# A change to a kernel

A Trainium2 kernel in Tile for eight cores. Each change is traced through the code before it is run; then its result is given, and at the end why.

## The inputs

From the reference program:

~~~python
D_MODEL = 1024
BATCH = 1
SEQ = 1024
DEPTH = 1
A_HEADS = 4
A_HEAD_DIM = 64
A_WIDTH = A_HEADS * A_HEAD_DIM
IDX_HEADS = 4
IDX_DIM = 64
TOPK_MAX = 256
B_GROUPS = 4
B_WIDTH = 256
B_GROUP_DIM = B_WIDTH // B_GROUPS
CHUNK = 128
C_HEADS = 4
C_HEAD_DIM = 32
C_V_DIM = 2 * C_HEAD_DIM
C_WIDTH = C_HEADS * C_V_DIM
N_BRANCH = 3
D_FF = 4 * D_MODEL
Q_BLOCK = 128
EPS = 1e-6
NEG = -1e30
IN_SIZES = (
    A_WIDTH, A_WIDTH, A_WIDTH,
    IDX_HEADS * IDX_DIM, IDX_DIM, IDX_HEADS,
    2 * B_WIDTH,
    C_HEADS * 2 * C_HEAD_DIM,
    C_HEADS * 2 * C_HEAD_DIM,
    C_WIDTH,
    N_BRANCH * D_MODEL,
)
N_IN = sum(IN_SIZES)
kernel_name = "hybrid_dsa_gmlp_diffattn_gated"
_first_inputs = setup_float32
_narrow_inputs = setup_float32
~~~

The reference program's inputs, by name, type and shape, before any split over the cores:

~~~text
x: bfloat16 [1, 1024, 1024]
attn_norm_g: bfloat16 [1, 1024]
w_in: bfloat16 [1, 1024, 5444]
idx_k_norm_g: bfloat16 [1, 64]
idx_k_norm_b: bfloat16 [1, 64]
sgu_norm_g: bfloat16 [1, 256]
sgu_norm_b: bfloat16 [1, 256]
sgu_w_s: bfloat16 [1, 4, 128, 128]
sgu_b_s: bfloat16 [1, 4, 128]
diff_lambda: bfloat16 [1, 4, 32]
diff_subln_g: bfloat16 [1, 64]
w_branch_a: bfloat16 [1, 256, 1024]
w_branch_b: bfloat16 [1, 256, 1024]
w_branch_c: bfloat16 [1, 256, 1024]
w_out: bfloat16 [1, 1024, 1024]
mlp_norm_g: bfloat16 [1, 1024]
w_ff1: bfloat16 [1, 1024, 4096]
w_ff2: bfloat16 [1, 4096, 1024]
final_norm_g: bfloat16 [1024]
~~~

## The kernel

This version passes the check below.

~~~python
import math
import numpy as np
import ml_dtypes
import concourse.bass as bass
import concourse.tile as tile
from concourse import mybir
from concourse.libnrt import PhysicalAddress, get_dma_mask_from_physical, logical_to_physical_core_id
from concourse.masks import make_identity
F32 = mybir.dt.float32
F16 = mybir.dt.float16
BF = mybir.dt.bfloat16
I16 = mybir.dt.int16
AF = mybir.ActivationFunctionType
OP = mybir.AluOpType
AX = mybir.AxisListType
ALL = [list(range(8))]
EPS = 1e-6
NEGV = -(2.0 ** 100)
UT, UK = 2.0 ** 60, 2.0 ** 80
def input_shard_spec():
    return {
        "x": (None, ("core_a", "core_b", "hbm"), None),
        "w_ff1": (None, None, "hbm"),
        "w_ff2": (None, None, "hbm"),
        "final_norm_g": ("hbm",),
    }
def kernel(tc, ins, outs):
    nc = tc.nc
    V, A, G, PE, SY = nc.vector, nc.scalar, nc.gpsimd, nc.tensor, nc.sync
    pos = np.arange(1024)
    cap_t = np.where(pos[None, :] <= pos[:, None], 16256.0, -16256.0)
    cap_d = nc.inline_tensor(cap_t.astype(ml_dtypes.bfloat16), name="cap_tbl")
    p = np.arange(128)
    tri_t = np.concatenate([np.where(p[None, :] <= p[:, None], 0.0, NEGV), np.where(p[None, :] >= p[:, None], 0.0, NEGV)], axis=1)
    tri_d = nc.inline_tensor(tri_t.astype(ml_dtypes.bfloat16), name="tri_tbl")
    from contextlib import ExitStack
    es = ExitStack()
    cp = es.enter_context(tc.tile_pool(name="cp", bufs=1))
    wp = es.enter_context(tc.tile_pool(name="wp", bufs=12))
    sp = es.enter_context(tc.tile_pool(name="sp", bufs=3))
    st = es.enter_context(tc.tile_pool(name="st", bufs=4))
    ps = es.enter_context(tc.psum_pool(name="ps", bufs=2))
    def after(ld, target):
        tc.add_manual_dep(ld.ins, target.ins.name, mybir.DependencyInfo(mybir.DependencyClass.Sync, mybir.DependencyReason.DATA), reason="order of loads")
    w_in = ins["w_in"][0]
    loads = []
    def ld(dst, src):
        i = SY.dma_start(out=dst, in_=src)
        loads.append(i)
        return i
    def throttle(n):
        if len(loads) > n:
            after(loads[-1], loads[-1 - n])
    def wt():
        return wp.tile([128, 8, 512], BF, name="w", tag="w")
    def wcols(t, o, a, b):
        return ld(t[:, :, o:o + b - a], w_in[:, a:b].rearrange("(k p) n -> p k n", p=128))
    xt = cp.tile([128, 1024], BF, name="xt")
    ld(xt[:], ins["x"][0])
    g12 = cp.tile([16, 128], BF, name="g12")
    ld(g12[0:8, :], ins["attn_norm_g"][0].rearrange("(k p) -> k p", p=128))
    ld(g12[8:16, :], ins["mlp_norm_g"][0].rearrange("(k p) -> k p", p=128))
    w_idx = wt()
    wcols(w_idx, 0, 768, 1092)
    w_qk = wt()
    wcols(w_qk, 0, 1604, 2116)
    kgb = cp.tile([128, 2], BF, name="kgb")
    for i in range(2):
        ld(kgb[64 * i:64 * i + 64, 0:1], ins["idx_k_norm_g"].rearrange("a d -> d a"))
        ld(kgb[64 * i:64 * i + 64, 1:2], ins["idx_k_norm_b"].rearrange("a d -> d a"))
    w_cv = wt()
    wcols(w_cv, 0, 2116, 2372)
    pid = SY.partition_id()
    tri = cp.tile([128, 2, 128], BF, name="tri")
    ld(tri[:], tri_d[:].rearrange("p (a b) -> p a b", a=2))
    wsg = cp.tile([128, 4, 128], BF, name="wsg")
    ld(wsg[:], ins["sgu_w_s"][0].rearrange("g t s -> t g s"))
    cap = sp.tile([128, 1024], BF, name="cap", tag="capeqn", bufs=1)
    ika = cp.tile([128, 8, 128], F16, name="ika")
    cr = cp.tile([128, 8, 128], F16, name="cr")
    yr = cp.tile([128, 8, 64], F16, name="yr")
    kva = sp.tile([128, 8, 520], F16, name="kva", tag="kva", bufs=1)
    hTa = [wp.tile([128, 8, 4, 128], F16, name="w", tag="w") for _ in range(2)]
    gs = wp.tile([128, 8, 3, 128], F16, name="w", tag="w")
    gt = cp.tile([128, 8, 384], F16, name="gt")
    gtb = gt[:].rearrange("p r (c t) -> p (r c) t", c=3)
    es.enter_context(tc.manual_schedule(engines={mybir.EngineType.PE, mybir.EngineType.Activation, mybir.EngineType.DVE, mybir.EngineType.Pool, mybir.EngineType.SP}))
    ecc = ExitStack()
    cc = ecc.enter_context(tc.collective(replica_groups=ALL, shared_outs=[ika[:], cr[:], yr[:], kva[:], hTa[0][:], hTa[1][:], gt[:]], sems=7))
    warm = cp.tile([128, 512], BF, name="warm")
    V.memset(warm[:], 0.5)
    kqT = cp.tile([128, 2, 8, 128], F16, name="kqT")
    qT = cp.tile([128, 4, 128], F16, name="qT")
    mpad = cp.tile([128, 8, 34], F16, name="mpad")
    G.memset(mpad[:], 0.0)
    G.memset(gs[:, 0, 0, 0:2], 0.0)
    wa0 = st.tile([128, 1], F32, name="wa0")
    A.activation(wa0[:], warm[:, 0:1], AF.Square)
    mhalf = cp.tile([128, 4], F32, name="mhalf")
    G.memset(mhalf[:], -0.5)
    idb = cp.tile([128, 128], BF, name="idb")
    make_identity(nc, idb[:])
    idf = cp.tile([128, 128], F16, name="idf")
    make_identity(nc, idf[:])
    ones = cp.tile([128, 1024], BF, name="ones")
    vaug = cp.tile([128, 8, 65], F16, name="vaug")
    kvm = cp.tile([128, 520], F16, name="kvm")
    def warmup(n, tag="O"):
        pw = ps.tile([128, 512], F32, name="pw", tag=tag)
        for _ in range(n):
            PE.matmul(pw[:], warm[:, 0:128], warm[:], start=True, stop=True)
    warmup(6)
    def rstd_of(ss, n, mul):
        m = st.tile([128, n], F32, name="rs_m", tag=f"rs_m{n}")
        V.tensor_scalar(m[:], ss, mul, EPS, OP.mult, OP.add)
        r = st.tile([128, n], F32, name="rs_r", tag=f"rs_r{n}")
        G.tensor_tensor(r[:], m[:], mhalf[:, 0:n], OP.pow)
        return r
    def rstd_two(s):
        m = st.tile([128, 1], F32, name="rs_m", tag="rs_m1")
        V.tensor_scalar(m[:], s[:, 0:1], s[:, 1:2], EPS, OP.add, OP.add)
        r = st.tile([128, 1], F32, name="rs_r", tag="rs_r1")
        G.tensor_tensor(r[:], m[:], mhalf[:, 0:1], OP.pow)
        return r
    def transpose4(src, ident, dt):
        t = ps.tile([128, 4, 128], dt, name="tp", tag="T")
        for k in range(4):
            PE.transpose(t[:, k, :], src[:, k * 128:(k + 1) * 128], ident[:])
        return t
    def bcast(ap, shape):
        return ap.to_broadcast(shape)
    j1 = sp.tile([128, 1024], BF, name="j1", tag="junk", bufs=1)
    s1 = st.tile([128, 2], F32, name="s1")
    A.activation(j1[:, 0:512], xt[:, 0:512], AF.Square, scale=1.0 / 32, accum_out=s1[:, 0:1])
    V.scalar_tensor_tensor(j1[:, 512:1024], xt[:, 512:1024], 1.0 / 1024, xt[:, 512:1024], OP.mult, OP.mult, accum_out=s1[:, 1:2])
    r1 = rstd_two(s1)
    tg = ps.tile([128, 16], BF, name="tg", tag="T")
    PE.transpose(tg[:], g12[:], idb[0:16, 0:16])
    gT = cp.tile([128, 16], F32, name="gT")
    A.copy(gT[:], tg[:])
    warmup(3)
    xh = sp.tile([128, 1024], F16, name="xh", tag="junk", bufs=1)
    V.tensor_scalar(xh[:], xt[:], r1[:], None, OP.mult)
    hT = cp.tile([128, 8, 128], F16, name="hT")
    th = [ps.tile([128, 5, 128], F16, name="th", tag="T") for _ in range(2)]
    for k in (5, 6, 7):
        PE.transpose(th[1][:, k - 5, :], xh[:, k * 128:(k + 1) * 128], idf[:])
    for k in range(5):
        PE.transpose(th[0][:, k, :], xh[:, k * 128:(k + 1) * 128], idf[:])
    for k in (5, 6, 7):
        A.activation(hT[:, k, :], th[1][:, k - 5, :], AF.Copy, scale=gT[:, k:k + 1])
    for a, b in ((0, 3), (3, 5)):
        V.tensor_tensor(hT[:, a:b, :], th[0][:, a:b, :], bcast(gT[:, a:b].unsqueeze(2), [128, b - a, 128]), OP.mult)
    pik = ps.tile([128, 512], F32, name="pik", tag="O")
    for k in range(8):
        PE.matmul(pik[:, 0:68], hT[:, k, :], w_idx[:, k, 256:324], start=(k == 0), stop=(k == 7))
    bst = st.tile([128, 6], F32, name="bst")
    V.bn_stats(bst[:], pik[:, 0:64])
    mv = st.tile([128, 2], F32, name="mv")
    V.bn_aggr(mv[:], bst[:])
    rk = rstd_of(mv[:, 1:2], 1, 1.0)
    piq = ps.tile([128, 512], F32, name="piq", tag="O")
    for c in range(2):
        for k in range(8):
            PE.matmul(piq[:, c * 128:c * 128 + 128], w_idx[:, k, c * 128:c * 128 + 128], hT[:, k, :], start=(k == 0), stop=(k == 7))
    qiT = cp.tile([128, 2, 128], F16, name="qiT")
    A.activation(qiT[:].rearrange("p c t -> p (c t)"), piq[:, 0:256], AF.Copy, scale=2.0 ** -6)
    kn = sp.tile([128, 2, 64], F16, name="kn", bufs=1)
    i_kn = V.tensor_scalar(kn[:], bcast(pik[:, 0:64].unsqueeze(1), [128, 2, 64]), mv[:, 0:1], rk[:], OP.subtract, OP.mult)
    tk = ps.tile([128, 128], F16, name="tk", tag="T")
    PE.transpose(tk[:], kn[:].rearrange("p a d -> p (a d)"), idf[:])
    pc = ps.tile([128, 512], F32, name="pc", tag="O")
    for k in range(8):
        PE.matmul(pc[:], hT[:, k, :], w_qk[:, k, :], start=(k == 0), stop=(k == 7))
    ikm = cp.tile([128, 128], F16, name="ikm")
    i_ikm = V.tensor_scalar(ikm[:], tk[:], kgb[:, 0:1], kgb[:, 1:2], OP.mult, OP.add)
    inc = cc.remote_dma_broadcast_einops(ika[:], ikm[:], remote_sem=cc.sems[0], repeat="R p f -> S p R f")
    cc.wait_inc(cc.sems[0], inc, acquire=[ika[:]])
    G.memset(kqT[:], 0.0)
    G.memset(kqT[32:34, 1, :, :], 256.0)
    G.memset(qT[:], 0.0)
    wi = cp.tile([128, 4], F32, name="wi")
    V.tensor_copy(wi[:], pik[:, 64:68])
    wa_ = st.tile([128, 1], F32, name="wa_")
    V.tensor_reduce(wa_[:], wi[:], AX.X, OP.max, apply_absolute_value=True)
    V.tensor_scalar(wa_[:], wa_[:], 1e-30, None, OP.max)
    wr_ = st.tile([128, 1], F32, name="wr_")
    V.reciprocal(wr_[:], wa_[:])
    V.tensor_scalar(wi[:], wi[:], wr_[:], None, OP.mult)
    dw = cp.tile([128, 4, 128], F16, name="dw")
    for h in range(4):
        i_dw = V.tensor_scalar(dw[:, h, :], idf[:], wi[:, h:h + 1], None, OP.mult)
    am2_ = st.tile([128, 2], F32, name="am2_")
    def dots(dst, h, n):
        b0 = 64 * (h % 2)
        PE.matmul(dst, qiT[b0:b0 + 64, h // 2, :], ika[b0:b0 + 64, 4 * n:4 * n + 4, :].rearrange("p r t -> p (r t)"), start=True, stop=True)
    rl = [[sp.tile([128, 2, 512], F16, name="rl", bufs=4) for _ in range(2)] for _ in range(2)]
    def wsum(n):
        psc = ps.tile([128, 512], F32, name="psc", tag="O")
        for h in range(4):
            PE.matmul(psc[:], dw[:, h, :], rl[n][h // 2][:, h % 2, :], start=(h == 0), stop=(h == 3))
        return psc
    pd = [ps.tile([128, 2, 512], F32, name="pd", tag="S") for _ in range(2)]
    for hp in range(2):
        for j in range(2):
            dots(pd[hp][:, j, :], 2 * hp + j, 0)
    pdt = [ps.tile([128, 512], F32, name="pdt", tag="T") for _ in range(2)]
    for j in range(2):
        dots(pdt[j][:], j, 1)
    i_r = A.activation(rl[0][1][:], pd[1][:], AF.Relu)
    A.activation(rl[1][0][:, 0, :], pdt[0][:], AF.Relu)
    pcv = ps.tile([128, 512], F32, name="pcv", tag="O")
    for k in range(8):
        PE.matmul(pcv[:, 0:256], hT[:, k, :], w_cv[:, k, 0:256], start=(k == 0), stop=(k == 7))
    cs = cp.tile([128, 8, 128], F16, name="cs")
    V.tensor_copy(cs[:, :, 0:32], pc[:, 0:256].rearrange("p (m d) -> p m d", m=8))
    V.tensor_copy(cs[:, :, 32:64], pc[:, 256:512].rearrange("p (m d) -> p m d", m=8))
    for c in range(2):
        i_cs = A.copy(cs[:, c:8:2, 64:128], pcv[:, 0:256].rearrange("p (m d) -> p m d", m=4))
    inc = cc.remote_dma_broadcast_einops(cr[:], cs[:], remote_sem=cc.sems[1], rearrange="R P S F -> S P R F")
    cc.wait_inc(cc.sems[1], inc, acquire=[cr[:]])
    w_uv = wt()
    after(ld(w_uv[:, 0:4, :], w_in[0:512, 1092:1604].rearrange("(k p) n -> p k n", p=128)), i_ikm)
    after(ld(cap[:], cap_d[bass.ds(pid * 128, 128), :]), i_ikm)
    uv2 = ld(w_uv[:, 4:8, :], w_in[512:1024, 1092:1604].rearrange("(k p) n -> p k n", p=128))
    after(uv2, i_dw)
    fgr = cp.tile([1, 512], BF, name="fgr")
    ld(fgr[:], ins["final_norm_g"][:].partition_broadcast(1))
    fg = cp.tile([128, 512], BF, name="fg")
    bs4 = cp.tile([4, 128], BF, name="bs4")
    ld(bs4[:], ins["sgu_b_s"][0])
    dl = cp.tile([128, 4, 32], BF, name="dl")
    ld(dl[:], ins["diff_lambda"][0].partition_broadcast(128))
    w_aq = wt()
    aq_ = wcols(w_aq, 0, 0, 512)
    w_av = wt()
    wcols(w_av, 0, 512, 768)
    vgb = cp.tile([128, 2, 256], BF, name="vgb")
    ld(vgb[:, 0, :], ins["sgu_norm_g"][0].partition_broadcast(128))
    ld(vgb[:, 1, :], ins["sgu_norm_b"][0].partition_broadcast(128))
    slg = cp.tile([128, 1], BF, name="slg")
    for i in range(2):
        ld(slg[i * 64:(i + 1) * 64, :], ins["diff_subln_g"].rearrange("a d -> d a"))
    w_gs = wt()
    ld(w_gs[:, :, 0:384], w_in[:, bass.ds(pid * 384 + 2372, 384)].rearrange("(k p) n -> p k n", p=128))
    big = []
    def big_ld(dst, src, ahead=3):
        k = dst.shape[1] // 2
        for i in range(2):
            big.append(ld(dst[:, i * k:i * k + k], src[:, i * k:i * k + k]))
            if len(big) > ahead:
                after(big[-1], big[-1 - ahead])
    def ld_br(nm):
        t = wt()
        v = t[:, 0:4, :].rearrange("p (k n) c -> p k (n c)", k=2)
        big_ld(v, ins[nm][0].rearrange("(k p) n -> p k n", p=128))
        w_br.append(v)
    w_br = []
    ld_br("w_branch_b")
    ld_br("w_branch_c")
    ld_br("w_branch_a")
    w_o = []
    for i in range(2):
        t = wt()
        big_ld(t[:], ins["w_out"][0][:, 512 * i:512 * (i + 1)].rearrange("(k p) n -> p k n", p=128))
        w_o.append(t)
    w1, w2 = [], []
    for i in range(4):
        t = wt()
        big_ld(t[:], ins["w_ff1"][0][:, 512 * i:512 * (i + 1)].rearrange("(k p) n -> p k n", p=128), 2)
        w1.append(t)
    for i in range(4):
        t = wt()
        big_ld(t[:], ins["w_ff2"][0][1024 * i:1024 * (i + 1), :].rearrange("(k p) n -> p k n", p=128), 2)
        w2.append(t)
    V.tensor_scalar(rl[0][0][:], pd[0][:], 0.0, None, OP.max)
    pd3 = ps.tile([128, 2, 512], F32, name="pd", tag="S")
    for j in range(2):
        dots(pd3[:, j, :], 2 + j, 1)
    after(aq_, A.activation(rl[1][0][:, 1, :], pdt[1][:], AF.Relu))
    sc0 = wsum(0)
    V.tensor_scalar(rl[1][1][:], pd3[:], 0.0, None, OP.max)
    V.tensor_reduce(am2_[:, 0:1], sc0[:], AX.X, OP.max, apply_absolute_value=True)
    sc1 = wsum(1)
    V.tensor_reduce(am2_[:, 1:2], sc1[:], AX.X, OP.max, apply_absolute_value=True)
    tq = ps.tile([64, 8, 128], F16, name="tq", tag="T")
    for r in range(8):
        PE.transpose(tq[:, r, :], cr[:, r, 0:64], idf[:])
    warmup(4, "T")
    for a in range(0, 8, 4):
        for c in range(2):
            A.copy(kqT[0:32, c, a:a + 4, :], tq[32 * c:32 * c + 32, a:a + 4, :])
    qcT, kcT = kqT[:, 0, :, :], kqT[:, 1, :, :]
    am = st.tile([128, 1], F32, name="am")
    V.tensor_scalar(am[:], am2_[:, 0:1], am2_[:, 1:2], 1e-30, OP.max, OP.max)
    V.tensor_scalar(am[:], am[:], 1.0 / 16000, None, OP.mult)
    ar = st.tile([128, 1], F32, name="ar")
    V.reciprocal(ar[:], am[:])
    key = cp.tile([128, 1024], I16, name="key")
    for n, sc in ((0, sc0), (1, sc1)):
        V.scalar_tensor_tensor(key[:, 512 * n:512 * n + 512], sc[:], ar[:], cap[:, 512 * n:512 * n + 512], OP.mult, OP.min)
    G.memset(vaug[:, :, 64:65], 1.0)
    G.memset(kvm[:, 256:520], 1.0)
    G.tensor_copy(vaug[:, :, 0:64], cr[:, :, 64:128])
    G.memset(ones[:], 1.0)
    G.tensor_copy(wa0[:], key[:, 0:1])
    for i in range(2):
        inc = cc.remote_dma_broadcast_einops(hTa[i][:].rearrange("p r a b -> p r (a b)"), hT[:, 4 * i:4 * i + 4, :].rearrange("p a b -> p (a b)"), remote_sem=cc.sems[4 + i], repeat="R p f -> S p R f")
        cc.wait_inc(cc.sems[4 + i], inc, acquire=[hTa[i][:]])
    mxc = cp.tile([128, 8], F32, name="mxc")
    Sx = {}
    def c_s(i):
        S = Sx[i] = ps.tile([128, 1024], F32, name="Sc", tag="S")
        for c in range(i // 4 + 1):
            hi = min(4 * c + 4, i + 1)
            diag = hi == i + 1
            PE.matmul(S[:, 512 * c:128 * hi], qcT[:, i, :], kcT[:, 4 * c:hi, :].rearrange("p a b -> p (a b)"), start=True, stop=not diag)
            if diag:
                PE.matmul(S[:, 128 * i:128 * i + 128], idb[:], tri[:, 0, :], start=False, stop=True)
    scs = {}
    def c_half(i):
        w = 128 * (i + 1)
        scs[i] = sp.tile([128, 1024], BF, name="scb", tag="rl", bufs=4)
        A.copy(scs[i][:, 0:w], Sx[i][:, 0:w])
    def c_max(i):
        w = 128 * (i + 1)
        V.tensor_scalar(scs[i][:, 0:w], scs[i][:, 0:w], 1.0, -3.0e38, OP.mult, OP.max, accum_out=mxc[:, i:i + 1])
    uv = sp.tile([128, 512], F32, name="uv", bufs=1)
    wsT = cp.tile([128, 4, 128], BF, name="wsT")
    bs = cp.tile([128, 4], F32, name="bs")
    pu_ = []
    def b0():
        pu_.append(ps.tile([128, 512], F32, name="puv", tag="O"))
        for k in range(4):
            PE.matmul(pu_[0][:], hT[:, k, :], w_uv[:, k, :], start=(k == 0), stop=False)
    def b1():
        puv = pu_[0]
        for k in range(4, 8):
            PE.matmul(puv[:], hT[:, k, :], w_uv[:, k, :], start=False, stop=(k == 7))
        tw = ps.tile([128, 5, 128], BF, name="tw", tag="T")
        for g in range(4):
            PE.transpose(tw[:, g, :], wsg[:, g, :], idb[:])
        PE.transpose(tw[:, 4, 0:4], bs4[:], idb[0:4, 0:4])
        ux = sp.tile([128, 512], F32, name="ux", tag="mg", bufs=2)
        A.copy(ux[:], puv[:])
        G.tensor_tensor(uv[:], ux[:], ux[:], OP.mult)
        G.tensor_scalar(uv[:], uv[:], 0.044715, 1.0, OP.mult, OP.add)
        G.tensor_tensor(uv[:], uv[:], ux[:], OP.mult)
        uvs.append(ux)
        A.copy(wsT[:], tw[:, 0:4, :])
        A.copy(bs[:], tw[:, 4, 0:4])
        G.affine_select(out=wsT[:], in_=wsT[:], compare_op=OP.is_ge, fill=0.0, base=0, pattern=[[0, 4], [1, 128]], channel_multiplier=-1)
    bst2 = st.tile([128, 6], F32, name="bst2")
    mv2 = st.tile([128, 2], F32, name="mv2")
    rv = st.tile([128, 1], F32, name="rv")
    vt = sp.tile([128, 256], F32, name="vt", bufs=1)
    vnb = sp.tile([128, 256], BF, name="vnb", bufs=1)
    yb = sp.tile([128, 256], BF, name="yb", bufs=1)
    def b3():
        G.tensor_scalar(rv[:], mv2[:, 1:2], EPS, None, OP.add)
        G.tensor_tensor(rv[:], rv[:], mhalf[:, 0:1], OP.pow)
        G.tensor_scalar(vt[:], uv[:, 256:512], mv2[:, 0:1], rv[:], OP.subtract, OP.mult)
        G.tensor_tensor(vt[:], vt[:], vgb[:, 0, :], OP.mult)
        G.tensor_tensor(vnb[:], vt[:], vgb[:, 1, :], OP.add)
    def b4():
        psg = ps.tile([128, 512], F32, name="psg", tag="O")
        for g in range(4):
            PE.matmul(psg[:, g * 64:g * 64 + 64], wsT[:, g, :], vnb[:, g * 64:g * 64 + 64], start=(g == 0), stop=(g == 3))
        for g in range(4):
            A.activation(vt[:, g * 64:g * 64 + 64], psg[:, g * 64:g * 64 + 64], AF.Identity, bias=bs[:, g:g + 1])
        G.tensor_tensor(yb[:], vt[:], uv[:, 0:256], OP.mult)
    uvs = []
    def gelu():
        A.activation(uv[:], uv[:], AF.Tanh, scale=math.sqrt(2 / math.pi))
        G.tensor_scalar(uv[:], uv[:], 1.0, 0.5, OP.add, OP.mult)
        G.tensor_tensor(uv[:], uv[:], uvs[0][:], OP.mult)
    def mnc0():
        V.tensor_scalar(mpad[:, :, 32:33], mxc[:].unsqueeze(2), -1.0 / 256, None, OP.mult)
    def mnc1():
        V.scalar_tensor_tensor(mpad[:, :, 33:34], mxc[:].unsqueeze(2), -1.0 / 256, mpad[:, :, 32:33], OP.mult, OP.subtract)
    def c_row():
        for a in range(0, 8, 4):
            tm = ps.tile([128, 4, 128], F32, name="tm", tag="T")
            for i in range(a, a + 4):
                PE.matmul(tm[0:34, i - a, :], mpad[:, i, :], idf[:], start=True, stop=True)
            A.copy(kqT[32:34, 0, a:a + 4, :], tm[32:34, :, :])
    ys = cp.tile([128, 8, 64], F16, name="ys")
    po_ = {}
    def c_st(i):
        S = ps.tile([128, 8, 128], F32, name="ScT", tag="S")
        for j in range(i + 1):
            PE.matmul(S[:, j, :], kqT[:, 1, j, :], kqT[:, 0, i, :], start=True, stop=(j != i))
        PE.matmul(S[:, i, :], idb[:], tri[:, 1, :], start=False, stop=True)
        pT = sp.tile([128, 8, 128], F16, name="pT", bufs=3)
        A.activation(pT[:, 0:i + 1, :], S[:, 0:i + 1, :], AF.Exp, scale=32 ** -0.5)
        return pT
    def c_pv(i, pT):
        if i % 4 == 0:
            po_[i // 4] = ps.tile([128, 4, 65], F32, name="poc", tag="T")
        for j in range(i + 1):
            PE.matmul(po_[i // 4][:, i % 4, :], pT[:, j, :], vaug[:, j, :], start=(j == 0), stop=(j == i))
    def c_norm(g):
        rc4 = st.tile([128, 4, 1], F32, name="rc4")
        V.reciprocal(rc4[:], po_[g][:, :, 64:65])
        V.tensor_tensor(ys[:, 4 * g:4 * g + 4, :], po_[g][:, :, 0:64], bcast(rc4[:], [128, 4, 64]), OP.mult)
    incs = {}
    def c_back():
        incs["y"] = cc.remote_dma_broadcast_einops(yr[:], ys[:], remote_sem=cc.sems[2], rearrange="R P S F -> S P R F")
    def c_back_wait():
        cc.wait_inc(cc.sems[2], incs["y"], acquire=[yr[:]])
    pk_ = []
    def a_k(cs_):
        if not pk_:
            pk_.append(ps.tile([128, 512], F32, name="pk", tag="O"))
        for c in cs_:
            for k in range(8):
                PE.matmul(pk_[0][:, c * 128:c * 128 + 128], w_aq[:, k, c * 128:c * 128 + 128], hT[:, k, :], start=(k == 0), stop=(k == 7))
    def a_v():
        pv = ps.tile([128, 512], F32, name="pv", tag="O")
        for k in range(8):
            PE.matmul(pv[:, 0:256], hT[:, k, :], w_av[:, k, 0:256], start=(k == 0), stop=(k == 7))
        A.copy(kvm[:, 0:256], pk_[0][:, 256:512])
        A.copy(kvm[:, 256:516].rearrange("p (h d) -> p h d", h=4)[:, :, 0:64], pv[:, 0:256].rearrange("p (h d) -> p h d", h=4))
        for b in range(2):
            A.copy(qT[64 * b:64 * b + 64, b:4:2, :], pk_[0][64 * b:64 * b + 64, 0:256].rearrange("p (c t) -> p c t", c=2))
        incs["a"] = cc.remote_dma_broadcast_einops(kva[:], kvm[:], remote_sem=cc.sems[3], repeat="R p f -> S p R f")
    nlam = cp.tile([128, 1], F32, name="nlam")
    slf = cp.tile([128, 1], F32, name="slf")
    le = st.tile([128, 2], F32, name="le")
    ls = st.tile([128, 2], F32, name="ls")
    lt_ = st.tile([128, 2, 32], F32, name="lt_", bufs=1)
    def lam0():
        V.tensor_tensor(lt_[:], dl[:, 0:4:2, :], dl[:, 1:4:2, :], OP.mult)
    def lam1():
        V.tensor_reduce(ls[:], lt_[:], AX.X, OP.add)
    def lam_exp():
        A.activation(le[:], ls[:], AF.Exp)
    def lam2():
        V.tensor_scalar(nlam[:], le[:, 1:2], le[:, 0:1], -0.2, OP.subtract, OP.add)
    yc = cp.tile([128, 4, 64], F32, name="yc")
    ycn = sp.tile([128, 4, 64], F16, name="ycn", bufs=1)
    ysq = sp.tile([128, 4, 64], F32, name="ysq", bufs=1)
    def yc1():
        G.tensor_scalar(slf[:], slg[:], 0.8, None, OP.mult)
        G.tensor_scalar(yc[:], yr[:, 1:8:2, :], nlam[:], None, OP.mult)
        G.tensor_tensor(yc[:], yc[:], yr[:, 0:8:2, :], OP.add)
        G.tensor_tensor(ysq[:], yc[:], yc[:], OP.mult)
    yss = st.tile([128, 4], F32, name="yss")
    def yc2():
        V.tensor_reduce(yss[:], ysq[:], AX.X, OP.add)
    def yc3():
        ry = st.tile([128, 4], F32, name="ry")
        G.tensor_scalar(ry[:], yss[:], 1.0 / 64, EPS, OP.mult, OP.add)
        G.tensor_tensor(ry[:], ry[:], mhalf[:], OP.pow)
        G.tensor_tensor(ycn[:], yc[:], bcast(ry[:].unsqueeze(2), [128, 4, 64]), OP.mult)
    pg_, gth_ = {}, {}
    def gate_mm(u, ks=range(8)):
        j, h = u // 2, 4 * (u % 2)
        if ks[0] == 0:
            pg_[u] = ps.tile([128, 512], F32, name="pg", tag="O")
        for k in ks:
            PE.matmul(pg_[u][:], w_gs[:, k, 128 * j:128 * j + 128], hTa[k // 4][:, h:h + 4, k % 4, :], start=(k == 0), stop=(k == 7))
    def gate_tanh(u):
        gth_[u] = sp.tile([128, 512], F16, name="gth", bufs=3)
        A.activation(gth_[u][:], pg_[u][:], AF.Tanh, scale=0.5)
    def gate_add(u, E=G):
        h = 4 * (u % 2)
        E.tensor_scalar(gs[:, h:h + 4, u // 2, :], gth_[u][:].rearrange("p (s t) -> p s t", s=4), 1.0, None, OP.add)
    def gate(u, ks=range(8)):
        gate_mm(u, ks)
        if ks[-1] == 7:
            gate_tanh(u)
            gate_add(u)
    def gates_back():
        incs["g"] = cc.remote_dma_broadcast_einops(gt[:], gs[:].rearrange("p s c t -> p s (c t)"), remote_sem=cc.sems[6], rearrange="R P S F -> S P R F")
        cc.wait_inc(cc.sems[6], incs["g"], acquire=[gt[:]])
    pbs_, mgs = {}, {}
    yT_ = {}
    def branch_t(j, tag):
        y, dt, idn = ((yb[:], BF, idb), (ycn[:].rearrange("p h d -> p (h d)"), F16, idf))[j]
        ty = ps.tile([128, 2, 128], dt, name="ty", tag=tag)
        for k in range(2):
            PE.transpose(ty[:, k, :], y[:, k * 128:k * 128 + 128], idn[:])
        yT = yT_[j] = sp.tile([128, 2, 128], dt, name=f"yT{j}", bufs=1)
        if j == 1:
            A.activation(yT[:], ty[:], AF.Copy, scale=slf[:])
        else:
            A.copy(yT[:], ty[:])
        pbs_[j] = sp.tile([128, 8, 128], F16, name="pbs", bufs=2)
    def branch_p(j, n, tag, yT):
        pb = ps.tile([128, 4, 128], F32, name="pb", tag=tag)
        for c in range(4):
            q = slice((4 * n + c) * 128, (4 * n + c) * 128 + 128)
            for k in range(2):
                PE.matmul(pb[:, c, :], w_br[j][:, k, q], yT[:, k, :], start=(k == 0), stop=(k == 1))
        return pb
    def branch_m(j, n, tag="O"):
        A.copy(pbs_[j][:, 4 * n:4 * n + 4, :], branch_p(j, n, tag, yT_[j])[:])
    def tmul(j, n, E=G):
        if j not in mgs:
            mgs[j] = sp.tile([128, 8, 128], F16, name="mg", tag="mg", bufs=2)
        a = slice(4 * n, 4 * n + 4)
        E.tensor_tensor(mgs[j][:, a, :], gtb[:, 8 * (j + 1) + 4 * n:8 * (j + 1) + 4 * n + 4, :], pbs_[j][:, a, :], OP.mult)
    def tsum(n, E=G):
        a = slice(4 * n, 4 * n + 4)
        E.tensor_tensor(mgs[0][:, a, :], mgs[0][:, a, :], mgs[1][:, a, :], OP.add)
    cand = cp.tile([128, 1], F32, name="cand")
    V.memset(cand[:], 0.0)
    cmp = sp.tile([128, 1024], BF, name="cmp", tag="junk", bufs=1)
    def bisect(b, f1=None, f2=None):
        cnt = st.tile([128, 1], F32, name="cnt")
        V.tensor_scalar(cmp[:], key[:], cand[:], 0.0, OP.is_ge, OP.add, accum_out=cnt[:])
        if f1 is not None:
            f1()
        d = st.tile([128, 1], F32, name="d")
        if b > 0:
            V.tensor_scalar(d[:], cnt[:], 255.5, 0.5, OP.is_ge, OP.subtract)
        else:
            V.tensor_scalar(d[:], cnt[:], 255.5, 1.0, OP.is_ge, OP.subtract)
        if f2 is not None:
            f2()
        if b > 0:
            V.scalar_tensor_tensor(cand[:], d[:], float(2 ** b), cand[:], OP.mult, OP.add)
        else:
            V.tensor_tensor(cand[:], d[:], cand[:], OP.add)
    pts = {}
    def cstep(i, fill=None):
        pts[i] = c_st(i)
        if fill is not None:
            fill()
        if i > 0:
            c_pv(i - 1, pts[i - 1])
    def cm(i):
        return lambda: c_max(i)
    def seq(*fs):
        def f():
            for g in fs:
                g()
        return f
    lo, hi = range(4), range(4, 8)
    for i in range(2):
        c_s(i)
        c_half(i)
    bisect(14, cm(0), cm(1))
    for i in range(2, 4):
        c_s(i)
        c_half(i)
    b0()
    b1()
    bisect(13, cm(2), cm(3))
    for i in range(4, 6):
        c_s(i)
        c_half(i)
    bisect(12, lam0, lam1)
    lam_exp()
    for i in range(6, 8):
        c_s(i)
        c_half(i)
    bisect(11, cm(4), cm(5))
    gelu()
    a_k((2, 3))
    a_k((0, 1))
    bisect(10, cm(6), cm(7))
    pfg = ps.tile([128, 512], F32, name="pfg", tag="T")
    PE.matmul(pfg[:], ones[0:1, 0:128], fgr[:], start=True, stop=True)
    a_v()
    bisect(9, mnc0, mnc1)
    c_row()
    A.copy(fg[:], pfg[:])
    bisect(8, lambda: V.bn_stats(bst2[:], uv[:, 256:512]), lambda: V.bn_aggr(mv2[:], bst2[:]))
    b3()
    bisect(7, lam2, None)
    cstep(0, lambda: gate(0, lo))
    cstep(1)
    cstep(2, lambda: gate(1, lo))
    cstep(3, lambda: gate(0, hi))
    bisect(6)
    cstep(4, lambda: gate(1, hi))
    b4()
    bisect(5)
    cstep(5)
    bisect(4)
    cstep(6, lambda: gate(2, lo))
    bisect(3)
    cstep(7)
    c_pv(7, pts[7])
    branch_t(0, "O")
    gate_mm(2, hi)
    bisect(2)
    bisect(1)
    bisect(0)
    cc.wait_inc(cc.sems[3], incs["a"], acquire=[kva[:]])
    V.tensor_scalar(cand[:], cand[:], -16100.0, None, OP.max)
    nbias = st.tile([128, 1], F32, name="nbias")
    V.tensor_scalar(nbias[:], cand[:], -1.0, -0.5, OP.mult, OP.add)
    eqn = sp.tile([128, 1024], BF, name="eqn", tag="capeqn", bufs=1)
    V.tensor_scalar(eqn[:], key[:], cand[:], -UT, OP.is_equal, OP.mult)
    c_norm(0)
    cbig = st.tile([128, 1], F32, name="cbig")
    V.tensor_scalar(cbig[:], cand[:], -UK, None, OP.mult)
    sg = st.tile([128, 1], F32, name="sg")
    sgj = sp.tile([128, 1024], BF, name="sgj", tag="junk", bufs=1)
    A.activation(sgj[:], key[:], AF.Sign, bias=nbias[:], accum_out=sg[:])
    kd = sp.tile([128, 1024], BF, name="kd", tag="mg", bufs=2)
    A.activation(kd[:], key[:], AF.Identity, bias=cbig[:], scale=UK)
    cum = sp.tile([128, 1024], F32, name="cum", tag="sm", bufs=3)
    V.tensor_tensor_scan(cum[:], ones[:], eqn[:], 0.0, OP.mult, OP.add)
    needn = st.tile([128, 1], F32, name="needn")
    V.tensor_scalar(needn[:], sg[:], 0.5 * UT, 255.5 * UT, OP.mult, OP.add)
    c_norm(1)
    c_back()
    c_back_wait()
    ex = sp.tile([128, 1024], BF, name="ex", tag="mg", bufs=2)
    V.scalar_tensor_tensor(ex[:], cum[:], needn[:], kd[:], OP.subtract, OP.add)
    V.tensor_scalar(ex[:], ex[:], 0.0, None, OP.min)
    def a_s(h):
        ch = h // 2
        S = ps.tile([128, 1024], F32, name="Sa", tag="S")
        for n in range(2):
            PE.matmul(S[:, n * 512:n * 512 + 512], qT[:, h, :], kva[:, 4 * n:4 * n + 4, ch * 128:ch * 128 + 128], start=True, stop=True)
        return S
    gate_tanh(2)
    gate_mm(3)
    Ss = [a_s(0), a_s(1)]
    gate_tanh(3)
    gate_mm(4)
    yc1()
    gate_add(2)
    gate_add(3)
    sms = {}
    def a_max(h):
        sm = sms[h] = sp.tile([128, 1024], F32, name="sm", tag="sm", bufs=3)
        mn = sms[h, 0] = st.tile([128, 1], F32, name="mn")
        V.tensor_tensor_reduce(sm[:], Ss[h][:], ex[:], -0.125, 3.0e38, OP.add, OP.min, mn[:])
    def a_exp(h):
        pa = sp.tile([128, 1024], F16, name="pa", tag="rl", bufs=4)
        A.activation(pa[:], sms[h][:], AF.Exp, bias=sms[h, 0][:], scale=-1.0)
        pas.append(pa)
    def a_t(pa, engs):
        pT = sp.tile([128, 8, 128], F16, name="pT", bufs=3)
        for i in range(2):
            t = transpose4(pa[:, 512 * i:512 * i + 512], idf, F16)
            if engs[i] is A:
                A.copy(pT[:, 4 * i:4 * i + 4, :], t[:])
            else:
                V.tensor_copy(pT[:, 4 * i:4 * i + 4, :], t[:])
        return pT
    def a_pv(h, pT):
        for j in range(8):
            PE.matmul(oa[:, h, :], pT[:, j, :], kva[:, j, 256 + 65 * h:256 + 65 * h + 65], start=(j == 0), stop=(j == 7))
    pas = []
    a_max(0)
    yc2()
    yc3()
    a_exp(0)
    gate_tanh(4)
    gate_mm(5, lo)
    Ss.append(a_s(2))
    a_max(1)
    a_exp(1)
    gate_mm(5, hi)
    Ss.append(a_s(3))
    a_max(2)
    gate_add(4, V)
    gate_tanh(5)
    a_exp(2)
    oa = ps.tile([128, 4, 65], F32, name="oa", tag="O")
    pT0 = a_t(pas[0], (V, V))
    gate_add(5, V)
    gates_back()
    ecc.close()
    a_max(3)
    pb0_ = [branch_p(0, 0, "S", yT_[0]), branch_p(0, 1, "O", yT_[0])]
    pT1 = a_t(pas[1], (A, V))
    a_exp(3)
    a_pv(0, pT0)
    branch_t(1, "S")
    for n in range(2):
        A.copy(pbs_[0][:, 4 * n:4 * n + 4, :], pb0_[n][:])
    pT2 = a_t(pas[2], (V, V))
    a_pv(1, pT1)
    pT3 = a_t(pas[3], (V, V))
    branch_m(1, 0)
    branch_m(1, 1, "S")
    a_pv(2, pT2)
    a_pv(3, pT3)
    warmup(3, "T")
    tmul(0, 1)
    tmul(1, 1)
    tsum(1)
    tmul(0, 0, V)
    ra = st.tile([128, 4, 1], F32, name="ra")
    V.reciprocal(ra[:], oa[:, :, 64:65])
    ya = sp.tile([128, 4, 64], F16, name="ya", bufs=1)
    V.tensor_tensor(ya[:], oa[:, :, 0:64], bcast(ra[:], [128, 4, 64]), OP.mult)
    tmul(1, 0, V)
    ty = ps.tile([128, 2, 128], F16, name="ty", tag="T")
    for k in range(2):
        PE.transpose(ty[:, k, :], ya[:].rearrange("p h d -> p (h d)")[:, k * 128:k * 128 + 128], idf[:])
    warmup(1)
    yaT = sp.tile([128, 2, 128], F16, name="yaT", bufs=1)
    V.tensor_copy(yaT[:], ty[:])
    mT = sp.tile([128, 8, 128], BF, name="mT", tag="rl", bufs=4)
    mga = sp.tile([128, 8, 128], F16, name="mga", tag="rl", bufs=4)
    tsum(0, V)
    pbs2 = [branch_p(2, n, "T", yaT) for n in range(2)]
    for n in range(2):
        a = slice(4 * n, 4 * n + 4)
        V.tensor_tensor(mga[:, a, :], gtb[:, a, :], pbs2[n][:], OP.mult)
        V.tensor_tensor(mT[:, a, :], mga[:, a, :], mgs[0][:, a, :], OP.add)
    x1b = sp.tile([128, 1024], BF, name="x1b", tag="junk", bufs=1)
    h2T = sp.tile([128, 8, 128], BF, name="h2T", tag="rl", bufs=4)
    po = [ps.tile([128, 512], F32, name="po", tag="O") for _ in range(2)]
    def w_out(n, ks):
        for k in ks:
            PE.matmul(po[n][:], mT[:, k, :], w_o[n][:, k, :], start=(k == 0), stop=(k == 7))
    def x1_of(n):
        sl = slice(n * 512, n * 512 + 512)
        V.scalar_tensor_tensor(x1b[:, sl], po[n][:], 0.5, xt[:, sl], OP.mult, OP.add)
    def h2_of(n):
        t = [ps.tile([128, 2, 128], BF, name="tp", tag="T") for _ in range(2)]
        for k in (2, 3, 0, 1):
            PE.transpose(t[k // 2][:, k % 2, :], x1b[:, (4 * n + k) * 128:(4 * n + k + 1) * 128], idb[:])
        for k in range(2, 4):
            A.activation(h2T[:, 4 * n + k, :], t[1][:, k - 2, :], AF.Copy, scale=gT[:, 8 + 4 * n + k:9 + 4 * n + k])
        V.tensor_tensor(h2T[:, 4 * n:4 * n + 2, :], t[0][:], bcast(gT[:, 8 + 4 * n:10 + 4 * n].unsqueeze(2), [128, 2, 128]), OP.mult)
    aTg = [wt() for _ in range(2)]
    aTv = [t[:].rearrange("p (a b) c -> p a (b c)", a=2) for t in aTg]
    h2g = sp.tile([128, 8, 128], BF, name="h2g", tag="rl", bufs=4)
    xg = sp.tile([128, 2, 513], F32, name="xg", tag="sm", bufs=3)
    ecc = ExitStack()
    cc = ecc.enter_context(tc.collective(replica_groups=ALL, shared_outs=[t[:] for t in aTg] + [h2g[:], xg[:]], sems=6))
    def arms():
        for arm in tc.SwitchCoreId([mybir.EngineType.Pool], n=256):
            lg = arm.logical
            yield lg % 8, [int(logical_to_physical_core_id(lg - lg % 8 + r, arm.node_id_4, trn_type="TRN2")) for r in range(8)]
    def send(phys, me, moves, sem):
        m = 0xFFFF
        for to, _, _ in moves:
            m &= get_dma_mask_from_physical(phys[me], phys[to])
        pieces = []
        for to, dst, src in moves:
            pa = PhysicalAddress.from_phys(phys[to])
            pieces.append(([src], [bass.Dst(dst, rid=pa.rid, pnc=pa.pnc, write_sem=sem.sem)]))
        cc.remote_dma_fused([bass.RemoteDMATransfer(dma_engine_mask=m, pieces=pieces)])
    pf_ = {}
    def ff1(u, f, ks):
        if (u, f) not in pf_:
            pf_[u, f] = ps.tile([128, 4, 128], F32, name="pf", tag="S")
        pf = pf_[u, f]
        for k in ks:
            for j in range(4):
                rhs = h2g[:, k, :] if u else h2T[:, k, :]
                PE.matmul(pf[:, j, :], w1[f][:, k, j * 128:j * 128 + 128], rhs, start=(k == 0 and j == 0), stop=(k == 7 and j == 3))
    w_out(0, lo)
    w_out(0, hi)
    x1_of(0)
    w_out(1, lo)
    h2_of(0)
    w_out(1, hi)
    x1_of(1)
    ff1(0, 0, lo)
    h2_of(1)
    ff1(0, 1, lo)
    for me, phys in arms():
        for n in range(2):
            a = slice(4 * n, 4 * n + 4)
            send(phys, me, [(me ^ 1, h2g[:, a, :], h2T[:, a, :])], cc.sems[n])
    for n in range(2):
        cc.wait_inc(cc.sems[n], 16, acquire=[h2g[:, 4 * n:4 * n + 4, :]])
    ff1(0, 0, hi)
    ff1(0, 1, hi)
    aT = sp.tile([128, 2, 4, 520], BF, name="aT", tag="kva", bufs=1)
    s2 = st.tile([128, 2], F32, name="s2")
    rq = st.tile([128, 1], F32, name="rq")
    x1 = sp.tile([128, 2, 513], F32, name="x1", tag="sm", bufs=3)
    def norm2():
        j2 = sp.tile([128, 1024], BF, name="j2", tag="mg", bufs=2)
        for n in range(2):
            sl = slice(n * 512, n * 512 + 512)
            V.scalar_tensor_tensor(x1[:, n, 0:512], po[n][:], 0.5, xt[:, sl], OP.mult, OP.add)
            A.activation(j2[:, sl], x1[:, n, 0:512], AF.Square, scale=1.0 / 32, accum_out=s2[:, n:n + 1])
        ss2 = st.tile([128, 1], F32, name="ss2")
        V.tensor_scalar(ss2[:], s2[:, 0:1], s2[:, 1:2], EPS, OP.add, OP.add)
        V.reciprocal(rq[:], ss2[:])
        V.tensor_copy(x1[:, :, 512:513], bcast(rq[:].unsqueeze(2), [128, 2, 1]))
    for u in range(2):
        for f in range(4):
            if u or f > 1:
                ff1(u, f, range(8))
            rr = sp.tile([128, 4, 128], BF, name="rr", bufs=2)
            A.activation(rr[:], pf_[u, f][:], AF.Relu)
            V.tensor_tensor(aT[:, u, f, 0:512].rearrange("p (a b) -> p a b", a=4), rr[:], rr[:], OP.mult)
            if u == 0 and f == 1:
                norm2()
    wa1 = st.tile([128, 1], F32, name="wa1")
    A.activation(wa1[:], warm[:, 0:1], AF.Sqrt)
    for me, phys in arms():
        b, c = me - me % 2, me % 2
        for u in range(2):
            p = (c + u) % 2
            for f in range(4):
                send(phys, me, [(b + d, aTv[c][:, p, f * 512:f * 512 + 512], aT[:, u, f, 0:512]) for d in range(2)], cc.sems[5 if p else 3 + c])
            if u == 0:
                send(phys, me, [(b + d, xg[:, c, :], x1[:, d, :]) for d in range(2)], cc.sems[2])
    cc.wait_inc(cc.sems[2], 32, acquire=[xg[:]])
    for c in range(2):
        cc.wait_inc(cc.sems[3 + c], 64, acquire=[aTv[c][:, 0, :]])
    cc.wait_inc(cc.sems[5], 128, acquire=[aTv[c][:, 1, :] for c in range(2)])
    ecc.close()
    x2 = sp.tile([128, 2, 513], F32, name="x2", tag="sm", bufs=3)
    s3 = cp.tile([128, 2, 4], F32, name="s3")
    j3 = sp.tile([128, 512], BF, name="j3", tag="junk", bufs=1)
    ob = sp.tile([128, 2, 512], BF, name="ob", tag="mg", bufs=2)
    s8 = cp.tile([128, 2, 4, 2, 4], F32, name="s8")
    epsc = cp.tile([128, 1], F32, name="epsc")
    ogs = [wt(), wt()]
    G.memset(epsc[:], EPS)
    G.memset(s3[:], 0.0)
    G.memset(s8[:], 0.0)
    for o in ogs:
        G.memset(o[:].bitcast(F32), 0.0)
    ov = [o[:].rearrange("p (r h) c -> p r (h c)", r=4) for o in ogs]
    out_r = outs[0][0].rearrange("(r p) f -> p r f", p=128)
    ecc = ExitStack()
    cc = ecc.enter_context(tc.collective(replica_groups=ALL, shared_outs=[o[:] for o in ogs] + [s8[:]], sems=4, alternate_barrier_sems=True))
    cuts = (((0, 256), (256, 512)), ((0, 256), (256, 384), (384, 448), (448, 512)))
    def rows(p):
        pieces, pys = cuts[p], {}
        def mm(i, ks):
            a, b = pieces[i]
            if i not in pys:
                pys[i] = ps.tile([128, 512], F32, name="py", tag="O")
            for c in ks:
                for q in range(16):
                    PE.matmul(pys[i][:, 0:b - a], aTv[c][:, p, q * 128:q * 128 + 128], w2[2 * c + q // 8][:, q % 8, a:b], start=(c == 0 and q == 0), stop=(c == 1 and q == 15))
        if p == 0:
            mm(0, (0,))
            mm(1, (0,))
        for i, (a, b) in enumerate(pieces):
            mm(i, (0, 1) if p else (1,))
            py = pys[i]
            V.scalar_tensor_tensor(x2[:, p, a:b], py[:, 0:b - a], xg[:, p, 512:513], xg[:, p, a:b], OP.mult, OP.add)
            A.activation(j3[:, a:b], x2[:, p, a:b], AF.Square, scale=1.0 / 32, accum_out=s3[:, p, i:i + 1])
            V.tensor_tensor(ob[:, p, a:b], x2[:, p, a:b], fg[:, a:b], OP.mult)
        for me, phys in arms():
            g, c = me // 2, me % 2
            for a, b in pieces:
                send(phys, me, [(0, ov[p][:, g, 512 * c + a:512 * c + b], ob[:, p, a:b])], cc.sems[p])
            send(phys, me, [(0, s8[:, p, g, c, :], s3[:, p, :])], cc.sems[2 + p])
            if me == 0:
                inc = sum(bin(get_dma_mask_from_physical(k, phys[0])).count("1") for k in phys)
                cc.wait_inc(cc.sems[2 + p], inc, acquire=[s8[:, p]])
                cc.wait_inc(cc.sems[p], len(pieces) * inc, acquire=[ov[p]])
    def store(p):
        sr = st.tile([128, 4], F32, name="sr")
        V.tensor_reduce(sr[:], s8[:, p].rearrange("p g c i -> p g (c i)"), axis=AX.X, op=OP.add)
        m3 = st.tile([128, 4], F32, name="m3")
        A.activation(m3[:], sr[:], AF.Sqrt, bias=epsc[:])
        r3 = st.tile([128, 4], F32, name="r3")
        V.reciprocal(r3[:], m3[:])
        for g in range(4):
            if g == 2:
                A.activation(ov[p][:, g, :], ov[p][:, g, :], AF.Copy, scale=r3[:, g:g + 1])
            else:
                V.tensor_scalar(ov[p][:, g, :], ov[p][:, g, :], r3[:, g:g + 1], None, OP.mult)
            SY.dma_start(out=out_r[:, 2 * g + p, :], in_=ov[p][:, g, :])
    rows(0)
    store(0)
    rows(1)
    store(1)
    ecc.close()
    es.close()
~~~

## The check

Each version is built for the chip and then run in the instruction-level simulator with its race detector on. The run must end, and the outputs must be finite and agree with the reference within bounds. A version can fail by a data race, a semaphore race, a deadlock, NaN or inf, wrong values, a read of memory that it has not written, or a refusal by the build. The simulator fills memory that was never written with NaN and refuses most reads of bytes that still belong to an earlier tile. Tile gives a tile its slot at its first write; tiles of one tag take their slots in the order in which the code first writes them, while other ready work may be reordered; a deadlock over slots is found when the kernel is built.

## Change 1, to the kernel above

~~~diff
--- before.py
+++ after.py
@@ -219,11 +219,9 @@
         i_cs = A.copy(cs[:, c:8:2, 64:128], pcv[:, 0:256].rearrange("p (m d) -> p m d", m=4))
     inc = cc.remote_dma_broadcast_einops(cr[:], cs[:], remote_sem=cc.sems[1], rearrange="R P S F -> S P R F")
     cc.wait_inc(cc.sems[1], inc, acquire=[cr[:]])
-    w_uv = wt()
-    after(ld(w_uv[:, 0:4, :], w_in[0:512, 1092:1604].rearrange("(k p) n -> p k n", p=128)), i_ikm)
     after(ld(cap[:], cap_d[bass.ds(pid * 128, 128), :]), i_ikm)
-    uv2 = ld(w_uv[:, 4:8, :], w_in[512:1024, 1092:1604].rearrange("(k p) n -> p k n", p=128))
-    after(uv2, i_dw)
+    w_gs = wt()
+    after(ld(w_gs[:, :, 0:384], w_in[:, bass.ds(pid * 384 + 2372, 384)].rearrange("(k p) n -> p k n", p=128)), i_ikm)
     fgr = cp.tile([1, 512], BF, name="fgr")
     ld(fgr[:], ins["final_norm_g"][:].partition_broadcast(1))
     fg = cp.tile([128, 512], BF, name="fg")
@@ -241,8 +239,8 @@
     slg = cp.tile([128, 1], BF, name="slg")
     for i in range(2):
         ld(slg[i * 64:(i + 1) * 64, :], ins["diff_subln_g"].rearrange("a d -> d a"))
-    w_gs = wt()
-    ld(w_gs[:, :, 0:384], w_in[:, bass.ds(pid * 384 + 2372, 384)].rearrange("(k p) n -> p k n", p=128))
+    w_uv = wt()
+    uv_ = [ld(w_uv[:, 4 * i:4 * i + 4, :], w_in[512 * i:512 * (i + 1), 1092:1604].rearrange("(k p) n -> p k n", p=128)) for i in range(2)]
     big = []
     def big_ld(dst, src, ahead=3):
         k = dst.shape[1] // 2
@@ -277,7 +275,7 @@
     pd3 = ps.tile([128, 2, 512], F32, name="pd", tag="S")
     for j in range(2):
         dots(pd3[:, j, :], 2 + j, 1)
-    after(aq_, A.activation(rl[1][0][:, 1, :], pdt[1][:], AF.Relu))
+    A.activation(rl[1][0][:, 1, :], pdt[1][:], AF.Relu)
     sc0 = wsum(0)
     V.tensor_scalar(rl[1][1][:], pd3[:], 0.0, None, OP.max)
     V.tensor_reduce(am2_[:, 0:1], sc0[:], AX.X, OP.max, apply_absolute_value=True)
@@ -289,7 +287,9 @@
     warmup(4, "T")
     for a in range(0, 8, 4):
         for c in range(2):
-            A.copy(kqT[0:32, c, a:a + 4, :], tq[32 * c:32 * c + 32, a:a + 4, :])
+            i_kq = A.copy(kqT[0:32, c, a:a + 4, :], tq[32 * c:32 * c + 32, a:a + 4, :])
+            if not a and not c:
+                after(aq_, i_kq)
     qcT, kcT = kqT[:, 0, :, :], kqT[:, 1, :, :]
     am = st.tile([128, 1], F32, name="am")
     V.tensor_scalar(am[:], am2_[:, 0:1], am2_[:, 1:2], 1e-30, OP.max, OP.max)
@@ -299,14 +299,13 @@
     key = cp.tile([128, 1024], I16, name="key")
     for n, sc in ((0, sc0), (1, sc1)):
         V.scalar_tensor_tensor(key[:, 512 * n:512 * n + 512], sc[:], ar[:], cap[:, 512 * n:512 * n + 512], OP.mult, OP.min)
+    for i in range(2):
+        inc = cc.remote_dma_broadcast_einops(hTa[i][:].rearrange("p r a b -> p r (a b)"), hT[:, 4 * i:4 * i + 4, :].rearrange("p a b -> p (a b)"), remote_sem=cc.sems[4 + i], repeat="R p f -> S p R f")
+        cc.wait_inc(cc.sems[4 + i], inc, acquire=[hTa[i][:]])
     G.memset(vaug[:, :, 64:65], 1.0)
     G.memset(kvm[:, 256:520], 1.0)
     G.tensor_copy(vaug[:, :, 0:64], cr[:, :, 64:128])
     G.memset(ones[:], 1.0)
-    G.tensor_copy(wa0[:], key[:, 0:1])
-    for i in range(2):
-        inc = cc.remote_dma_broadcast_einops(hTa[i][:].rearrange("p r a b -> p r (a b)"), hT[:, 4 * i:4 * i + 4, :].rearrange("p a b -> p (a b)"), remote_sem=cc.sems[4 + i], repeat="R p f -> S p R f")
-        cc.wait_inc(cc.sems[4 + i], inc, acquire=[hTa[i][:]])
     mxc = cp.tile([128, 8], F32, name="mxc")
     Sx = {}
     def c_s(i):
@@ -538,6 +537,7 @@
                 g()
         return f
     lo, hi = range(4), range(4, 8)
+    lo, hi = range(4), range(4, 8)
     for i in range(2):
         c_s(i)
         c_half(i)
@@ -545,47 +545,46 @@
     for i in range(2, 4):
         c_s(i)
         c_half(i)
-    b0()
-    b1()
+    gate_mm(0, lo)
+    gate_mm(1, lo)
     bisect(13, cm(2), cm(3))
     for i in range(4, 6):
         c_s(i)
         c_half(i)
+    gate_mm(0, hi)
     bisect(12, lam0, lam1)
     lam_exp()
     for i in range(6, 8):
         c_s(i)
         c_half(i)
+    gate_tanh(0)
+    gate_add(0)
+    gate_mm(1, hi)
+    gate_tanh(1)
+    gate_add(1)
     bisect(11, cm(4), cm(5))
-    gelu()
-    a_k((2, 3))
-    a_k((0, 1))
     bisect(10, cm(6), cm(7))
     pfg = ps.tile([128, 512], F32, name="pfg", tag="T")
     PE.matmul(pfg[:], ones[0:1, 0:128], fgr[:], start=True, stop=True)
-    a_v()
+    A.copy(fg[:], pfg[:])
+    gate(2)
     bisect(9, mnc0, mnc1)
     c_row()
-    A.copy(fg[:], pfg[:])
-    bisect(8, lambda: V.bn_stats(bst2[:], uv[:, 256:512]), lambda: V.bn_aggr(mv2[:], bst2[:]))
-    b3()
+    bisect(8)
     bisect(7, lam2, None)
-    cstep(0, lambda: gate(0, lo))
-    cstep(1)
-    cstep(2, lambda: gate(1, lo))
-    cstep(3, lambda: gate(0, hi))
+    cstep(0, lambda: a_k((2, 3)))
+    cstep(1, lambda: a_k((0, 1)))
+    cstep(2, a_v)
     bisect(6)
-    cstep(4, lambda: gate(1, hi))
-    b4()
+    cstep(3, b0)
     bisect(5)
-    cstep(5)
+    cstep(4, b1)
     bisect(4)
-    cstep(6, lambda: gate(2, lo))
+    cstep(5, lambda: gate(3, lo))
     bisect(3)
+    cstep(6, lambda: gate(3, hi))
     cstep(7)
     c_pv(7, pts[7])
-    branch_t(0, "O")
-    gate_mm(2, hi)
     bisect(2)
     bisect(1)
     bisect(0)
@@ -595,7 +594,6 @@
     V.tensor_scalar(nbias[:], cand[:], -1.0, -0.5, OP.mult, OP.add)
     eqn = sp.tile([128, 1024], BF, name="eqn", tag="capeqn", bufs=1)
     V.tensor_scalar(eqn[:], key[:], cand[:], -UT, OP.is_equal, OP.mult)
-    c_norm(0)
     cbig = st.tile([128, 1], F32, name="cbig")
     V.tensor_scalar(cbig[:], cand[:], -UK, None, OP.mult)
     sg = st.tile([128, 1], F32, name="sg")
@@ -603,6 +601,8 @@
     A.activation(sgj[:], key[:], AF.Sign, bias=nbias[:], accum_out=sg[:])
     kd = sp.tile([128, 1024], BF, name="kd", tag="mg", bufs=2)
     A.activation(kd[:], key[:], AF.Identity, bias=cbig[:], scale=UK)
+    gelu()
+    c_norm(0)
     cum = sp.tile([128, 1024], F32, name="cum", tag="sm", bufs=3)
     V.tensor_tensor_scan(cum[:], ones[:], eqn[:], 0.0, OP.mult, OP.add)
     needn = st.tile([128, 1], F32, name="needn")
@@ -619,14 +619,9 @@
         for n in range(2):
             PE.matmul(S[:, n * 512:n * 512 + 512], qT[:, h, :], kva[:, 4 * n:4 * n + 4, ch * 128:ch * 128 + 128], start=True, stop=True)
         return S
-    gate_tanh(2)
-    gate_mm(3)
     Ss = [a_s(0), a_s(1)]
-    gate_tanh(3)
     gate_mm(4)
     yc1()
-    gate_add(2)
-    gate_add(3)
     sms = {}
     def a_max(h):
         sm = sms[h] = sp.tile([128, 1024], F32, name="sm", tag="sm", bufs=3)
@@ -650,24 +645,28 @@
             PE.matmul(oa[:, h, :], pT[:, j, :], kva[:, j, 256 + 65 * h:256 + 65 * h + 65], start=(j == 0), stop=(j == 7))
     pas = []
     a_max(0)
+    gate_tanh(4)
+    gate_add(4, V)
+    gate_mm(5)
+    a_exp(0)
+    gate_tanh(5)
+    V.bn_stats(bst2[:], uv[:, 256:512])
+    V.bn_aggr(mv2[:], bst2[:])
+    Ss.append(a_s(2))
+    a_max(1)
+    gate_add(5, V)
+    gates_back()
+    b3()
     yc2()
     yc3()
-    a_exp(0)
-    gate_tanh(4)
-    gate_mm(5, lo)
-    Ss.append(a_s(2))
-    a_max(1)
     a_exp(1)
-    gate_mm(5, hi)
     Ss.append(a_s(3))
     a_max(2)
-    gate_add(4, V)
-    gate_tanh(5)
     a_exp(2)
+    b4()
+    branch_t(0, "T")
     oa = ps.tile([128, 4, 65], F32, name="oa", tag="O")
     pT0 = a_t(pas[0], (V, V))
-    gate_add(5, V)
-    gates_back()
     ecc.close()
     a_max(3)
     pb0_ = [branch_p(0, 0, "S", yT_[0]), branch_p(0, 1, "O", yT_[0])]
~~~

### Trace

1. Hunks in order.
   - `w_gs` (tag "w") loads where `w_uv` did, after `cap`, tied to `i_ikm`. `w_uv` loads where `w_gs` did, untied.
   - `aq_` now depends on the first `kqT` copy instead of a Relu.
   - The two `hTa` broadcasts (`sems[4]`, `sems[5]`) move ahead of the Pool memsets, and `G.tensor_copy(wa0[:], key[:, 0:1])` goes.
   - `lo, hi` is assigned twice.
   - Gates 0 to 3 run early. `a_k`, `a_v`, `b0`, `b1` move into `cstep` fills (PSUM tags "O", "T").
   - `gelu` goes after `kd` (tag "mg"), followed by `c_norm(0)`.
   - Gates 4 and 5, `bn_stats`, `gates_back` (`sems[6]`), `b3` and `b4` are reordered; `branch_t(0)` uses "T" instead of "O".

2. Tag "w" has 12 slots. The first writes are `w_idx`, `w_qk`, `w_cv`, two `hTa`, `gs`, then `w_gs`, `w_aq`, `w_av`, `w_uv`, and `w_br` b and c: 12 in all. `w_br` a and both `w_o` take slots 13 to 15, reusing `w_idx`, `w_qk` and `w_cv`, all finished by `pcv`. The eight `w1`/`w2` tiles need eight releases: `w_aq` and `w_av` (cstep 2), `w_uv` (cstep 4), `w_gs` with the two `hTa` and `gs` (gate 5 and its send), and `w_br` b. None of those releases needs a w1 or w2 tile. The loads wait longer, but no cycle forms.

3. Does `after(aq_, i_kq)` block SP on work that needs a later load? `i_kq` reads `tq`, which needs `cr`. `cr` needs `w_cv`, loaded earlier. PE before it runs `wsum`, needing `dw` and `rl`, which need no later load. `cap`, `fgr`, `bs4` and `dl` stand before `aq_` in the SP queue. Closed: nothing ahead of `i_kq` needs `w_aq` or any load behind it. `w_gs` and `cap` wait for `i_ikm`, which needs `kgb`, loaded at the top.

4. `hTa` is sent earlier. Its source `hT` is complete before `pik`. The destinations are in `shared_outs`, on "w" slots with no earlier tenant. `gate_mm(0, lo)` reads `hTa[0][:, 0:4, 0..3, :]`, behind `wait_inc(cc.sems[4], ..., acquire=[hTa[0][:]])`. The removed copy only delayed the sends; `wa0` has no other reader. Each of `sems[4]` and `sems[5]` still receives one broadcast and one wait. If the wait holds Pool, `vaug`, `kvm` and `ones` come later, but their readers carry tile dependencies, and every core sends `i=0` before waiting on it.

5. Tag "O", two slots, in PE order: `sc0`, `sc1`, `pg0`, `pg1`, `pg2`, `pk`, `pv`, `puv`, `pg3`, `pg4`, `pg5`, `psg`, then `pb` and `oa`.
   - `pg0` and `pg1` need the key operations finished. They stay open together while `c_s` uses "S", in separate banks, so no start flag of one clears the other's bits (the Trainium skill, PSUM page: the zero region is one bank).
   - `gate_tanh(0)` stands on ScalarE after `c_half(7)`, which needs `c_s(7)`, ahead of `gate_mm(1, hi)` on PE. `pg2` needs only tanh 0.
   - `pk` needs tanh 1 and `pv` needs tanh 2, both already issued. `puv` needs the `a_v` copies, from cstep 2. `pg3` takes the other slot.
   - `pg4` and `pg5` need earlier reads; `psg` needs tanh 4. Each release precedes its demand in program order.

6. "rl" slots for `scs`: `c_half(4)` needs `c_max(0)` (bisect 14), and `c_half(6)` and `c_half(7)` need `c_max(2)` and `c_max(3)` (bisect 13). Each comes earlier on VectorE. `lam_exp` waits for `lam1` in bisect 12, which needs only `dl`. Closed.

7. Tag "T": could `tw` in `b1` starve the poc tiles? At cstep 4 `po_[0]`, from `c_pv(0)` in cstep 1, holds one slot, while `pfg` and both `tm` have been copied. `tw` takes the other and is released by the `wsT` and `bs` copies. `po_[1]` is first written by `c_pv(4)` in cstep 5. Even if it had to take `po_[0]`'s slot, `c_norm(0)` follows only bisects, `nbias`, `eqn` and `cbig` on VectorE, none of which needs later PE work, and `c_pv(3)` has run. Closed either way. `branch_t(0, "T")` comes after both `c_norm` calls.

8. Tag "mg", two slots: `ux` (cstep 4), `kd`, `ex`, then the `mgs`. `ux` is 512 × 4 = 2048 bytes and `kd` 1024 × 2 = 2048. `ux` now lives until the last Pool multiply of `gelu`. `kd` uses the untouched second slot. `ex` on VectorE must wait for `ux` or `kd`; `kd` is read by `ex` itself, so it must be `ux`. Pool's `gelu` needs ScalarE's Tanh, which follows `sgj` and `kd`, which need `nbias` and `cbig` from before `ex`. Pool needs nothing of `ex` there, so no cycle.

9. `bn_stats` reads `uv` after `gelu`'s last write; `bn_aggr` writes `mv2` before `b3`. `rv`, `vt`, `vnb`, `psg` and `yb` follow in writer-before-reader order. `wsT` and `bs` come from `b1`. The Pool operations in `b3` touch SBUF only; ScalarE reads `psg`, so no PSUM operand reaches GpSimd.

10. `gates_back` needs all six `gate_add` calls: 0 to 2 run early on Pool, 3 in cstep 6 (`gate(3, hi)` ends with k=7), 4 and 5 on VectorE just before it. VectorE reaches `gate_add(5, V)` after `a_max(1)`, which needs `Ss[1]` and `ex`, and after tanh 5, which stands behind `a_exp(0)`, which needs `a_max(0)`. PE runs `gate_mm(5)` before `a_s(2)`, whose "S" slot comes from `a_max(0)`. "sm", three slots: `cum`, sm0, sm1; sm2 reuses `cum` after `ex`, and sm3 waits for `a_exp(0)`. Should Pool hold at `sems[6]`, all cores have sent by then without `b3`. `yc2` needs `ysq` from `yc1`, earlier on Pool.

11. PE then stops at `b4` for `vnb` and at `branch_t(0)` for `yb`. Pool's `b3` and `yc3` need only `gates_back`, `mv2` and `yc2`, none behind that PE stop. `a_s(2)` is already issued, so `a_max(2)` does not hang.

12. The `a_k`/`a_v` move: `kvm`'s ones are set by Pool earlier, the send follows the copies, and `wait_inc(cc.sems[3], incs["a"])` stands after bisect 0. `c_row` writes `kqT[32:34, 0]` after every `c_s`, as those scores need. `pfg` reads `ones` and `fgr`, both written. The second `lo, hi` changes nothing.

13. Weighing: the arithmetic is unchanged, every moved reader follows its writer, and semaphore counts are equal. The riskiest access is `gate_mm(0, lo)` reading `hTa[0]` early, closed by its `acquire`; next is `ex` waiting on `ux`, closed by step 8. The forecast is a pass, with residual risk in slot order.

Verdict before the run: it passes the check (chance of passing: 83 in 100).

### Result

The version passed the check.

## Why change 1 passed

A near version deadlocked:

~~~text
concourse.bass_interp.DeadlockException: Deadlock detected!
Tile pv_644 (needed by I-645, InstMatmult from kernel.py::420) is waiting for a slot of tag 'O' of pool 'ps' (bufs=2); all of that tag's slots are held by pg_556, pk_596.
Tile w_353 (needed by I-354, InstDMACopy from kernel.py::48) is waiting for a slot of tag 'w' (without tag= or offset=, a tile's tag is its name) of pool 'wp' (bufs=12); all of that tag's slots are held by w_136, w_137, w_138, w_313, w_324, w_332, w_335, w_338, w_341, w_344, w_347, w_350.
If the tiles on a line above must be live at the same time, raise bufs= for their tag or give some of them another tag.
[cut]
~~~

From that version to this one:

~~~diff
--- before.py
+++ after.py
@@ -568,5 +568,5 @@
     PE.matmul(pfg[:], ones[0:1, 0:128], fgr[:], start=True, stop=True)
     A.copy(fg[:], pfg[:])
-    gate_mm(2, lo)
+    gate(2)
     bisect(9, mnc0, mnc1)
     c_row()
@@ -577,14 +577,13 @@
     cstep(2, a_v)
     bisect(6)
-    cstep(3, lambda: gate(2, hi))
+    cstep(3, b0)
     bisect(5)
-    cstep(4, b0)
+    cstep(4, b1)
     bisect(4)
-    cstep(5, b1)
+    cstep(5, lambda: gate(3, lo))
     bisect(3)
-    cstep(6, lambda: gate(3, lo))
+    cstep(6, lambda: gate(3, hi))
     cstep(7)
     c_pv(7, pts[7])
-    gate(3, hi)
     bisect(2)
     bisect(1)
~~~

The riskiest place is tag "O" of the PSUM pool, `bufs=2`, when `a_v` first writes `pv`. At that moment `pk` must still be held. The first `A.copy` of `a_v` reads only `pk_`, the second reads `pv`, and the `qT` copies that read `pk_` again stand behind that one on ScalarE, whose instructions `tc.manual_schedule` keeps in the order written. So `pv` needs the other slot.

In this version `gate(2)` runs all eight k steps, then `gate_tanh(2)` reads `pg_[2]`, its last reader, before `cstep(2, a_v)`. The slot is free and `pv` takes it.

The near version had `gate_mm(2, lo)` there and finished the tile only in `cstep(3, lambda: gate(2, hi))`, behind `a_v` on TensorE. `pg` could not be released before `pv` ran. The message says so: `pv_644` waits for tag 'O', held by `pg_556` and `pk_596`. The `w_353` line is likely a consequence: tag "w" tiles stay held because the work that would read them is stuck behind `pv`. The cycle was found at build, so no program existed.

The deciding rule comes from the message: a tile waits for a slot until a holder is released. Behaviour on a chip: not run.

The trace in hindsight. Step 5 decided it: "`pk` needs tanh 1 and `pv` needs tanh 2, both already issued" is the order that the near version broke.

Two "only" claims fail, harmlessly. Step 7, "follows only bisects, `nbias`, `eqn` and `cbig`", omits the clamp `V.tensor_scalar(cand[:], cand[:], -16100.0, None, OP.max)`, which needs no PE work. Step 11, "need only `gates_back`, `mv2` and `yc2`", omits that `b3` reads `uv` and `vgb` and `yc3` reads `yc`, all written earlier. Step 2 also dates the release of `w_aq` to cstep 2; its last reader, `a_k((0, 1))`, is the fill of cstep 1, so that slot is free sooner.

Steps 4 and 10 guessed that Pool might hold at a wait; by default `cc.wait_inc` executes nothing and holds no engine. The result settles the slot doubts on "w", "rl", "T", "mg" and "sm" for the build and simulator only.

To carry over. When matmul groups are split and moved between other work on a two-slot PSUM tag, under a `tc.manual_schedule` that lists the engines, list that tag's first writes in code order and check that each holder's last access comes before the next tile needing its slot, following the in-order queues of the engines that write and read it.
